# A change to a kernel

A Trainium2 kernel in Tile for eight cores. Each change is traced through the code before it is run; then its result is given, and at the end why.

## The inputs

From the reference program:

~~~python
D_MODEL = 1024
BATCH = 1
SEQ = 256
DEPTH = 1
D_MIX = D_MODEL
N_MIXERS = 4
GROUP_W = D_MIX // N_MIXERS
CONF_KERNEL = 31
CONF_GROUPS = 4
GN_EPS = 1e-5
SCONV_KERNEL = 3
ATT_HEADS = 4
HEAD_DIM = GROUP_W // ATT_HEADS
MOBA_BLOCK = 256
MOBA_TOP_K = 3
Q_BLOCK = 128
LRU_BLOCKS = 4
LRU_BLOCK_W = GROUP_W // LRU_BLOCKS
LRU_CONV = 4
LRU_C = 8.0
D_FF = 4 * D_MODEL
RMS_EPS = 1e-6
CONF_COLS = 2 * GROUP_W
SC_COLS = 3 * GROUP_W
ATT_COLS = 3 * GROUP_W
LRU_COLS = 2 * GROUP_W
IN_COLS = CONF_COLS + SC_COLS + ATT_COLS + LRU_COLS
kernel_name = "hybrid_parallel_groups_moba_rglru_conv"
_drawn_inputs = setup_float32
def setup_float32(seed: int = 0) -> dict:
    key = jax.random.key(0)
    ks = jax.random.split(key, 24)
    f32 = jnp.float32
    def nrm(k, shape, scale):
        return jax.random.normal(k, shape, f32) * scale
    def gain(k, shape):
        return 1.0 + 0.05 * jax.random.normal(k, shape, f32)
    u = jax.random.uniform(ks[20], (DEPTH, GROUP_W), f32, 0.9, 0.999)
    base = u ** (1.0 / LRU_C)
    lru_lam = jnp.log(base) - jnp.log1p(-base)
    return {
        "x": jax.random.normal(ks[0], (BATCH, SEQ, D_MODEL), f32),
        "pre_mix_g": gain(ks[1], (DEPTH, D_MODEL)),
        "w_in": nrm(ks[2], (DEPTH, D_MODEL, IN_COLS), D_MODEL ** -0.5),
        "conf_dw_w": nrm(ks[3], (DEPTH, CONF_KERNEL, GROUP_W), CONF_KERNEL ** -0.5),
        "conf_dw_b": nrm(ks[4], (DEPTH, GROUP_W), 0.02),
        "conf_gn_g": gain(ks[5], (DEPTH, GROUP_W)),
        "conf_gn_b": nrm(ks[6], (DEPTH, GROUP_W), 0.02),
        "sconv_w": nrm(ks[7], (DEPTH, SCONV_KERNEL, GROUP_W), SCONV_KERNEL ** -0.5),
        "lru_conv_w": nrm(ks[8], (DEPTH, LRU_CONV, GROUP_W), LRU_CONV ** -0.5),
        "lru_conv_b": nrm(ks[9], (DEPTH, GROUP_W), 0.02),
        "lru_wa": nrm(ks[10], (DEPTH, LRU_BLOCKS, LRU_BLOCK_W, LRU_BLOCK_W), LRU_BLOCK_W ** -0.5),
        "lru_ba": nrm(ks[11], (DEPTH, GROUP_W), 0.02),
        "lru_wx": nrm(ks[12], (DEPTH, LRU_BLOCKS, LRU_BLOCK_W, LRU_BLOCK_W), LRU_BLOCK_W ** -0.5),
        "lru_bx": nrm(ks[13], (DEPTH, GROUP_W), 0.02),
        "lru_lam": lru_lam,
        "w_out": nrm(ks[14], (DEPTH, D_MIX, D_MODEL), D_MIX ** -0.5),
        "post_mix_g": gain(ks[15], (DEPTH, D_MODEL)),
        "pre_mlp_g": gain(ks[16], (DEPTH, D_MODEL)),
        "mlp_w1": nrm(ks[17], (DEPTH, D_MODEL, D_FF), D_MODEL ** -0.5),
        "mlp_w2": nrm(ks[18], (DEPTH, D_FF, D_MODEL), D_FF ** -0.5),
        "post_mlp_g": gain(ks[19], (DEPTH, D_MODEL)),
    }
def setup_float32(seed=0):
    import zlib
    import numpy as np
    out = dict(_drawn_inputs(seed))
    spreads = {}
    factors = {'conf_dw_b': 3.614, 'conf_gn_b': 7.267, 'lru_ba': 59.076, 'lru_bx': 35.296}
    for name, (base, spread) in spreads.items():
        noise = np.random.default_rng([zlib.crc32(name.encode()), seed]).standard_normal(out[name].shape)
        drawn = base * np.exp(spread * noise) if base else spread * noise
        out[name] = __import__('jax').numpy.asarray(drawn.astype(out[name].dtype))
    for name, factor in factors.items():
        out[name] = (out[name] * factor).astype(out[name].dtype)
    return out
def setup_inputs():
    return {k: jnp.asarray(v).astype(jnp.bfloat16) for k, v in setup_float32(0).items()}
~~~

## The kernel

This version passes the check below.

~~~python
import concourse.bass as bass
from concourse import mybir
from concourse.libnrt import ArmIdentity
E = mybir.EngineType
AF = mybir.ActivationFunctionType
OP = mybir.AluOpType
AX = mybir.AxisListType
BF = mybir.dt.bfloat16
F32 = mybir.dt.float32
GROUPS = [list(range(8))]
_RANK = [ArmIdentity(k, n=128).logical % 8 for k in range(128)]
ALIKE = [x for x in range(1, 128) if all(_RANK[k] == _RANK[k ^ x] for k in range(128))]
ARM_ENGINES = [E.PE, E.DVE, E.Activation, E.Pool, E.SP]
NEG = -1.0e30
LN1P = [.9999964239, -.4998741238, .3317990258, -.2407338084, .1676540711, -.0953293897, .0360884937, -.0064535442]
def input_shard_spec():
    a8 = ("core_a", "core_b", "hbm")
    g4 = ("core_a", "core_b")
    vec = (None, g4)
    return {
        "w_in": (None, None, "hbm"),
        "conf_dw_w": (None, None, g4), "conf_dw_b": vec, "conf_gn_g": vec, "conf_gn_b": vec,
        "sconv_w": (None, None, g4), "lru_conv_w": (None, None, g4), "lru_conv_b": vec,
        "lru_wa": (None, g4, None, None), "lru_ba": vec, "lru_wx": (None, g4, None, None),
        "lru_bx": vec, "lru_lam": vec,
        "mlp_w1": (None, None, a8), "mlp_w2": (None, a8, None),
    }
def kernel(tc, ins, outs):
    nc = tc.nc
    V, S, P, T, SY = nc.vector, nc.scalar, nc.gpsimd, nc.tensor, nc.sync
    x = ins["x"][0]
    w_in = ins["w_in"][0]
    with tc.sbuf_pool(name="sb", bufs=1) as sb, tc.psum_pool(name="ps", bufs=1) as pp:
        def st(name, shape, dt=BF):
            return sb.tile(shape, dt, name=name)
        bank = [pp.tile([128, 512], F32, name=f"bank{i}") for i in range(8)]
        def pbf(i):
            return bank[i][:].bitcast(BF)
        xt = st("xt", [128, 2, 1024])
        wt = st("wt", [128, 8, 320])
        wo = st("wo", [128, 8, 1024])
        w1 = st("w1", [128, 8, 512])
        w2 = st("w2", [128, 4, 1024])
        hT = st("hT", [128, 8, 256])
        sqj = st("sqj", [128, 1024])
        sqk = st("sqk", [128, 1024])
        ident = st("ident", [128, 128])
        ones = st("ones", [128, 256])
        tri = st("tri", [128, 128])
        rows = st("rows", [8, 128])
        gcol = st("gcol", [128, 8], F32)
        ss = st("ss", [128, 2], F32)
        mhalf = st("mhalf", [128, 2], F32)
        ss2 = st("ss2", [128, 2], F32)
        rst = st("rst", [128, 2], F32)
        diag = st("diag", [128, 2, 128])
        rbc = st("rbc", [128, 256], F32)
        y = st("y", [128, 256])
        yr = st("yr", [128, 8, 32])
        xres = st("xres", [128, 256])
        xg = st("xg", [128, 256])
        gpm = st("gpm", [128, 256], F32)
        gpl = st("gpl", [128, 256], F32)
        gpo = st("gpo", [128, 256], F32)
        gp2 = st("gp2", [128, 256], F32)
        gall = st("gall", [4, 3, 256])
        gsel = st("gsel", [4, 128])
        msel = st("msel", [128, 32], F32)
        bsel = st("bsel", [128, 128])
        rsel = st("rsel", [128, 2, 32])
        epsn = st("epsn", [128, 1], F32)
        crow = st("crow", [64, 64])
        crov = st("crov", [8, 64])
        crol = st("crol", [8, 64])
        vcol = st("vcol", [128, 16], F32)
        lamc = st("lamc", [64, 1])
        ln_ = st("ln_", [64, 8], F32)
        ccol = st("ccol", [128, 64], F32)
        ctap = st("ctap", [128, 32])
        cmat = st("cmat", [128, 64])
        hsel = st("hsel", [128, 2])
        lconv = st("lconv", [128, 16, 64])
        sdiag = st("sdiag", [128, 3, 64])
        ua = st("ua", [128, 256])
        ub = st("ub", [128, 256])
        uc = st("uc", [128, 256])
        zb = st("zb", [128, 288])
        th = st("th", [128, 256])
        sq = st("sq", [128, 128])
        bc = st("bc", [128, 4], F32)
        gv = st("gv", [128, 2], F32)
        gr = st("gr", [128, 2], F32)
        f0 = st("f0", [128, 128], F32)
        f1 = st("f1", [128, 128], F32)
        f2 = st("f2", [128, 128], F32)
        f3 = st("f3", [128, 128], F32)
        f4 = st("f4", [128, 128], F32)
        f5 = st("f5", [128, 128], F32)
        h0 = st("h0", [128, 128], F32)
        hc = st("hc", [128, 1], F32)
        tr = st("tr", [128, 128])
        ti = st("ti", [128, 128])
        xc = st("xc", [128, 128])
        gs = st("gs", [128, 128])
        g1 = st("g1", [128, 128])
        g2 = st("g2", [128, 128])
        g3 = st("g3", [128, 128])
        gg = st("gg", [128, 128])
        wld = st("wld", [64, 2, 64])
        wab = st("wab", [128, 2, 128])
        qa = st("qa", [128, 256])
        ka = st("ka", [128, 256])
        pe_ = st("pexp", [128, 384])
        pt = st("ptT", [128, 384])
        vv = st("vv", [128, 2, 64])
        nm = st("nm", [128, 2], F32)
        sm = st("sm", [128, 2], F32)
        rsm = st("rsm", [128, 2], F32)
        sp = st("sp", [128, 4], F32)
        gate = st("gate", [128, 16])
        dmy = st("dmy", [128, 2], F32)
        def warm(n, w=256):
            for _ in range(n):
                T.matmul(bank[7][:, 0:w], lhsT=ones[:, 0:128], rhs=ones[:, 0:w], start=True, stop=True)
        with tc.manual_schedule(engines={E.PE, E.DVE, E.Activation, E.Pool, E.SP}):
            V.memset(ones[:], 1.0)
            V.memset(crow[:], 0.0)
            V.memset(crov[:], 0.0)
            V.memset(crol[:], 0.0)
            V.memset(dmy[:], 1.0)
            V.memset(epsn[:], 1e-6)
            V.memset(mhalf[:], -0.5)
            V.memset(zb[:], 0.0)
            SY.dma_start(out=xt[:, 0, :], in_=x[0:128, :])
            S.dma_start(out=xt[:, 1, :], in_=x[128:256, :])
            P.dma_start(out=rows[:], in_=ins["pre_mix_g"][0].rearrange("(k p) -> k p", p=128))
            S.dma_start(out=crow[0:31, :], in_=ins["conf_dw_w"][0])
            S.activation(dmy[:, 0:1], dmy[:, 0:1], AF.Exp)
            pid = SY.partition_id()
            wk = w_in.rearrange("(k p) f -> p k f", p=128)
            wtv = wt[:].rearrange("p k (i f) -> p k i f", i=5)
            base = (pid // 2) * 64
            first = base + (pid % 2) * 768
            second = base + (1 - pid % 2) * 768
            for i, off in enumerate((first, first + 256, second, second + 256, base + 512)):
                SY.dma_start(out=wtv[:, :, i], in_=wk[:, :, bass.ds(off, 64)])
            P.affine_select(out=ident[:], in_=ones[:, 0:128], pattern=[[-1, 128]], compare_op=OP.is_equal,
                            fill=0.0, base=0, channel_multiplier=1)
            P.dma_start(out=lamc[:], in_=ins["lru_lam"][0].unsqueeze(1))
            P.dma_start(out=crow[32:36, :], in_=ins["lru_conv_w"][0])
            for i, nme in enumerate(["lru_conv_b", "lru_ba", "lru_bx"]):
                P.dma_start(out=crol[i:i + 1, :], in_=ins[nme][:, :])
            P.dma_start(out=wld[:, 0, :], in_=ins["lru_wa"][0, 0])
            P.dma_start(out=wld[:, 1, :], in_=ins["lru_wx"][0, 0])
            for i, nme in enumerate(["conf_dw_b", "conf_gn_g", "conf_gn_b"]):
                SY.dma_start(out=crov[i:i + 1, :], in_=ins[nme][:, :])
            SY.dma_start(out=crov[4:7, :], in_=ins["sconv_w"][0])
            for i, nme in enumerate(["post_mix_g", "pre_mlp_g", "post_mlp_g"]):
                SY.dma_start(out=gall[:, i, :], in_=ins[nme][0].rearrange("(j f) -> j f", j=4))
            wov = ins["w_out"][0].rearrange("(s m g c) d -> s m g c d", s=2, m=2, g=4)
            for g_ in range(4):
                for s_ in range(2):
                    SY.dma_start(out=wo[0:64, 2 * g_ + s_, :], in_=wov[s_, 0, g_])
                    SY.dma_start(out=wo[64:128, 2 * g_ + s_, :], in_=wov[s_, 1, g_])
            for j in range(4):
                V.tensor_copy(gsel[:, 32 * j:32 * j + 32], ident[0:4, j:j + 1].to_broadcast([4, 32]))
            warm(12)
            T.transpose(pbf(5)[:, 0:8], rows[:], ident[0:8, 0:8])
            for aid in tc.SwitchCoreId([E.PE, E.DVE, E.Activation, E.Pool], n=128, alike=ALIKE):
                r = aid.logical % 8
                g, kind = r // 2, r % 2
                def vcols(src):
                    for hh in range(2):
                        T.transpose(pbf(6)[hh * 64:hh * 64 + 64, 512:520], src[:], ident[0:8, 0:8])
                    V.tensor_copy(vcol[:, 0:8], pbf(6)[:, 512:520])
                if kind == 0:
                    V.memset(cmat[:], -1.0 / 64)
                    V.memset(hsel[:], 0.0)
                    V.memset(ctap[:], 0.0)
                    V.memset(hsel[0:64, 0:1], 1.0 / 64)
                    V.memset(hsel[64:128, 1:2], 1.0 / 64)
                    V.tensor_tensor(cmat[0:64, :], cmat[0:64, :], ident[0:64, 0:64], op=OP.add)
                    V.tensor_tensor(cmat[64:128, :], cmat[64:128, :], ident[64:128, 64:128], op=OP.add)
                else:
                    V.memset(wab[:], 0.0)
                    S.activation(ln_[:, 0:1], lamc[:], AF.Abs)
                    S.activation(ln_[:, 1:2], ln_[:, 0:1], AF.Exp, scale=-1.0)
                    P.tensor_scalar(ln_[:, 2:3], ln_[:, 1:2], LN1P[7], LN1P[6], op0=OP.mult, op1=OP.add)
                    for a_ in LN1P[5::-1]:
                        P.tensor_scalar(ln_[:, 2:3], ln_[:, 2:3], ln_[:, 1:2], a_, op0=OP.mult, op1=OP.add)
                    P.tensor_scalar(ln_[:, 3:4], lamc[:], -1.0, 0.0, op0=OP.mult, op1=OP.max)
                for t in range(2):
                    V.scalar_tensor_tensor(sqk[:, 0:512], xt[:, t, 0:512], 1.0, xt[:, t, 0:512], op0=OP.mult, op1=OP.mult,
                                           accum_out=ss[:, t:t + 1])
                    S.activation(sqj[:, 0:512], xt[:, t, 512:1024], AF.Square, accum_out=ss2[:, t:t + 1])
                for t in range(2):
                    for k in range(8):
                        b, o = k // 4, (k % 4) * 256
                        T.transpose(pbf(b)[:, o + t * 128:o + t * 128 + 128], xt[:, t, k * 128:(k + 1) * 128], ident[:])
                V.tensor_tensor(ss[:], ss[:], ss2[:], op=OP.add)
                V.tensor_copy(gcol[:], pbf(5)[:, 0:8])
                V.tensor_scalar(rst[:], ss[:], 1.0 / 1024, 1e-6, op0=OP.mult, op1=OP.add)
                P.tensor_tensor(rst[:], rst[:], mhalf[:], op=OP.pow)
                for k in range(4):
                    V.tensor_scalar(hT[:, k, :], pbf(0)[:, k * 256:k * 256 + 256], gcol[:, k:k + 1], None, op0=OP.mult)
                    S.activation(hT[:, 4 + k, :], pbf(1)[:, k * 256:k * 256 + 256], AF.Copy, scale=gcol[:, 4 + k:5 + k])
                for hh in range(2):
                    T.transpose(pbf(6)[hh * 64:hh * 64 + 64, 0:64], crow[:], ident[0:64, 0:64])
                for j in range(4):
                    T.matmul(bank[7][32 * j:32 * j + 32, 256:512], lhsT=ident[:, 32 * (r % 4):32 * (r % 4) + 32],
                             rhs=xt[:, r // 4, 256 * j:256 * j + 256], start=True, stop=True, tile_position=(0, 32 * j))
                psA, psB, ps3 = bank[2][:, 0:256], bank[3][:, 0:256], bank[4][64:128, 0:256]
                if kind == 1:
                    vcols(crol)
                for k in (0, 4, 1, 5, 2, 6, 3, 7):
                    T.matmul(psA, lhsT=wt[:, k, 0:128], rhs=hT[:, k, :], start=k == 0, stop=k == 7)
                for t in range(2):
                    V.tensor_scalar(diag[:, t, :], ident[:], rst[:, t:t + 1], None, op0=OP.mult)
                for t in range(2):
                    T.matmul(bank[5][:, t * 128:t * 128 + 128], lhsT=ones[:, 0:128], rhs=diag[:, t, :], start=True, stop=True)
                V.tensor_copy(ccol[:], pbf(6)[:, 0:64])
                if kind == 1:
                    for hh in range(2):
                        q = slice(hh * 64, hh * 64 + 64)
                        V.tensor_copy(wab[q, :, q], wld[:])
                    V.tensor_scalar(bc[:, 0:2], vcol[:, 1:3], 0.5, None, op0=OP.mult)
                S.copy(rbc[:], bank[5][:, 0:256])
                if kind == 0:
                    V.tensor_scalar(ctap[0:64, 0:31], ccol[0:64, 0:31], 0.5, None, op0=OP.mult)
                    V.tensor_scalar(ctap[64:128, 0:30], ccol[64:128, 1:31], 0.5, None, op0=OP.mult)
                    tapv = ctap[:].rearrange("p (i two) -> p i two", two=2)
                    for hf in range(2):
                        P.tensor_tensor(lconv[:, 8 * hf:8 * hf + 8, :], cmat[:].unsqueeze(1).to_broadcast([128, 8, 64]),
                                        tapv[:, 8 * hf:8 * hf + 8, 0:1].to_broadcast([128, 8, 64]), op=OP.mult)
                    V.tensor_tensor(ua[:], psA, rbc[:], op=OP.mult)
                    S.activation(th[0:64, :], ua[64:128, :], AF.Tanh, scale=0.5)
                    for k in range(8):
                        T.matmul(psB, lhsT=wt[:, k, 128:256], rhs=hT[:, k, :], start=k == 0, stop=k == 7)
                    V.scalar_tensor_tensor(zb[0:64, 30:286], th[0:64, :], 1.0, ua[0:64, :], op0=OP.add, op1=OP.mult)
                    V.tensor_copy(zb[64:128, 29:285], zb[0:64, 30:286])
                    for k in range(4):
                        T.matmul(ps3, lhsT=wt[:, k, 256:320], rhs=hT[:, k, :], start=k == 0, stop=False)
                    vcols(crov)
                    V.tensor_copy(sq[0:64, 0:1], vcol[0:64, 0:1])
                    V.tensor_scalar(bc[:, 1:3], vcol[:, 1:3], 0.5, None, op0=OP.mult)
                    psc = bank[0][:, 0:128]
                    for hh in range(2):
                        T.matmul(bank[6][hh * 64:hh * 64 + 64, 300:301], lhsT=cmat[0:64, :], rhs=sq[0:64, 0:1],
                                 start=True, stop=True)
                    V.tensor_tensor(ub[64:128, :], psB[0:64, :], rbc[0:64, :], op=OP.mult)
                    V.tensor_tensor(uc[64:128, :], psB[64:128, :], rbc[64:128, :], op=OP.mult)
                    V.tensor_tensor(th[64:128, :], ub[64:128, :], uc[64:128, :], op=OP.mult)
                    for i in range(3):
                        V.tensor_scalar(sdiag[64:128, i, :], ident[64:128, 64:128], vcol[64:128, 4 + i:5 + i],
                                        None, op0=OP.mult)
                    V.tensor_copy(bc[:, 0:1], bank[6][:, 300:301])
                    for i in range(16):
                        for hh in range(2):
                            T.matmul(bank[0][hh * 64:hh * 64 + 64, 0:128], lhsT=lconv[:, i, :],
                                     rhs=zb[:, 2 * i + 128 * hh:2 * i + 128 * hh + 128], start=i == 0, stop=i == 15)
                    for k in range(4, 8):
                        T.matmul(ps3, lhsT=wt[:, k, 256:320], rhs=hT[:, k, :], start=False, stop=k == 7)
                    S.activation(sq[:], psc, AF.Square, bias=bc[:, 0:1])
                    S.activation(f1[:], psc, AF.Identity, bias=bc[:, 0:1])
                    T.matmul(bank[1][:, 0:2], lhsT=sq[:], rhs=hsel[:], start=True, stop=True)
                    V.tensor_scalar(gv[:], bank[1][:, 0:2], 1e-5, None, op0=OP.add)
                    P.tensor_tensor(gr[:], gv[:], mhalf[:], op=OP.pow)
                    pss = bank[6][64:128, 0:256]
                    T.matmul(pss, lhsT=sdiag[64:128, 2, :], rhs=th[64:128, :], start=True, stop=False)
                    T.matmul(bank[6][64:128, 1:256], lhsT=sdiag[64:128, 1, :], rhs=th[64:128, 0:255], start=False, stop=False)
                    T.matmul(bank[6][64:128, 2:256], lhsT=sdiag[64:128, 0, :], rhs=th[64:128, 0:254], start=False, stop=True)
                    V.tensor_tensor(ub[64:128, :], ps3, rbc[64:128, :], op=OP.mult)
                    V.tensor_scalar(diag[:, 0, :], ident[:], gr[:, 0:1], None, op0=OP.mult)
                    S.activation(diag[:, 1, :], ident[:], AF.Copy, scale=gr[:, 1:2])
                    for hh in range(2):
                        T.matmul(bank[5][hh * 64:hh * 64 + 64, 0:128], lhsT=ones[:, 0:64], rhs=diag[:, hh, :],
                                 start=True, stop=True)
                    V.tensor_tensor(y[64:128, :], pss, ub[64:128, :], op=OP.mult)
                    V.tensor_tensor(f2[:], f1[:], bank[5][:, 0:128], op=OP.mult)
                    S.activation(f3[:], f2[:], AF.Tanh, scale=bc[:, 1:2], bias=bc[:, 2:3])
                    V.tensor_scalar(f4[:], f2[:], bc[:, 1:2], bc[:, 2:3], op0=OP.mult, op1=OP.add)
                    for hh in range(2):
                        q = slice(hh * 64, hh * 64 + 64)
                        V.scalar_tensor_tensor(y[0:64, hh * 128:hh * 128 + 128], f3[q, :], 1.0, f4[q, :],
                                               op0=OP.add, op1=OP.mult)
                    S.activation(dmy[:, 1:2], dmy[:, 1:2], AF.Sqrt)
                else:
                    for i in range(2):
                        V.tensor_scalar(lconv[0:64, i, :], ident[0:64, 0:64], ccol[0:64, 32 + 2 * i:33 + 2 * i],
                                        None, op0=OP.mult)
                        V.tensor_scalar(lconv[64:128, i, :], ident[64:128, 64:128], ccol[64:128, 33 + 2 * i:34 + 2 * i],
                                        None, op0=OP.mult)
                    V.tensor_scalar(ln_[:, 4:5], ln_[:, 2:3], ln_[:, 1:2], ln_[:, 3:4], op0=OP.mult, op1=OP.add)
                    for hh in range(2):
                        q = slice(hh * 64, hh * 64 + 64)
                        V.tensor_scalar(sp[q, 0:1], ln_[:, 4:5], 4.0, None, op0=OP.mult)
                        V.tensor_scalar(sp[q, 1:2], ln_[:, 4:5], -4.0, None, op0=OP.mult)
                    P.memset(tri[:], 0.0)
                    P.affine_select(out=tri[:], in_=tri[:], pattern=[[-1, 128]], compare_op=OP.is_ge,
                                    fill=NEG, base=0, channel_multiplier=1)
                    P.memset(qa[64:65, :], 2.0 ** (-2.0 * (g + 1)))
                    P.iota(ka[64:65, :], pattern=[[1, 256]], base=0, channel_multiplier=0,
                           allow_small_or_imprecise_dtypes=True)
                    V.tensor_tensor(zb[0:64, 3:259], psA[0:64, :], rbc[0:64, :], op=OP.mult)
                    V.tensor_copy(zb[64:128, 2:258], zb[0:64, 3:259])
                    for hh in range(2):
                        V.tensor_tensor(gs[hh * 64:hh * 64 + 64, :], psA[64:128, hh * 128:hh * 128 + 128],
                                        rbc[64:128, hh * 128:hh * 128 + 128], op=OP.mult)
                    for k in range(4):
                        T.matmul(psB, lhsT=wt[:, k, 128:256], rhs=hT[:, k, :], start=k == 0, stop=k == 7)
                    for hh in range(2):
                        for i in range(2):
                            T.matmul(bank[6][hh * 64:hh * 64 + 64, 128:256], lhsT=lconv[:, i, :],
                                     rhs=zb[:, 2 * i + 128 * hh:2 * i + 128 * hh + 128], start=i == 0, stop=i == 1)
                    S.activation(xc[:], bank[6][:, 128:256], AF.Identity, bias=vcol[:, 0:1])
                    for k in range(4, 8):
                        T.matmul(psB, lhsT=wt[:, k, 128:256], rhs=hT[:, k, :], start=k == 0, stop=k == 7)
                    T.matmul(bank[7][:, 0:128], lhsT=wab[:, 0, :], rhs=xc[:], start=True, stop=True)
                    T.matmul(bank[5][:, 256:384], lhsT=wab[:, 1, :], rhs=xc[:], start=True, stop=True)
                    S.activation(tr[:], bank[7][:, 0:128], AF.Tanh, scale=0.5, bias=bc[:, 0:1])
                    S.activation(f0[:], tr[:], AF.Exp, scale=sp[:, 1:2], bias=sp[:, 1:2])
                    S.activation(f1[:], tr[:], AF.Tanh, scale=sp[:, 0:1], bias=sp[:, 0:1])
                    S.activation(ti[:], bank[5][:, 256:384], AF.Tanh, scale=0.5, bias=bc[:, 1:2])
                    P.tensor_tensor(g1[:], gs[:], gs[:], op=OP.mult)
                    P.tensor_scalar(g1[:], g1[:], 0.044715, 1.0, op0=OP.mult, op1=OP.add)
                    P.tensor_tensor(g2[:], g1[:], gs[:], op=OP.mult)
                    V.scalar_tensor_tensor(qa[0:64, :], psB[0:64, :], 0.125, rbc[0:64, :], op0=OP.mult, op1=OP.mult)
                    V.tensor_tensor(ka[0:64, :], psB[64:128, :], rbc[64:128, :], op=OP.mult)
                    s0, s1 = bank[0][:, 0:128], bank[1][:, 0:256]
                    T.matmul(s0, lhsT=qa[0:65, 0:128], rhs=ka[0:65, 0:128], start=True, stop=False)
                    T.matmul(s1, lhsT=qa[0:65, 128:256], rhs=ka[0:65, :], start=True, stop=False)
                    T.matmul(s0, lhsT=ident[:], rhs=tri[:], start=False, stop=True)
                    T.matmul(bank[1][:, 128:256], lhsT=ident[:], rhs=tri[:], start=False, stop=True)
                    for t in range(2):
                        for k in range(8):
                            T.matmul(bank[4][:, t * 64:t * 64 + 64], lhsT=hT[:, k, t * 128:t * 128 + 128],
                                     rhs=wt[:, k, 256:320], start=k == 0, stop=k == 7)
                    V.scalar_tensor_tensor(f5[:], ti[:], 1.0, xc[:], op0=OP.add, op1=OP.mult)
                    V.tensor_reduce(nm[:, 0:1], s0, axis=AX.X, op=OP.max, negate=True)
                    V.tensor_reduce(nm[:, 1:2], s1, axis=AX.X, op=OP.max, negate=True)
                    V.tensor_tensor(f2[:], f0[:], f0[:], op=OP.mult)
                    V.scalar_tensor_tensor(f3[:], f2[:], 1.0, f1[:], op0=OP.add, op1=OP.mult)
                    S.activation(g3[:], g2[:], AF.Tanh, scale=0.7978845608028654)
                    S.activation(pe_[:, 0:128], s0, AF.Exp, bias=nm[:, 0:1], accum_out=sm[:, 0:1])
                    S.activation(pe_[:, 128:384], s1, AF.Exp, bias=nm[:, 1:2], accum_out=sm[:, 1:2])
                    S.activation(f4[:], f3[:], AF.Sqrt, scale=0.25)
                    for t in range(2):
                        V.tensor_scalar(vv[:, t, :], bank[4][:, t * 64:t * 64 + 64], rst[:, t:t + 1], None, op0=OP.mult)
                    V.reciprocal(rsm[:], sm[:])
                    V.tensor_scalar(pe_[:, 0:128], pe_[:, 0:128], rsm[:, 0:1], None, op0=OP.mult)
                    V.tensor_scalar(pe_[:, 128:384], pe_[:, 128:384], rsm[:, 1:2], None, op0=OP.mult)
                    for t in range(3):
                        T.transpose(pbf(2)[:, t * 128:t * 128 + 128], pe_[:, t * 128:t * 128 + 128], ident[:])
                    V.scalar_tensor_tensor(gg[:], g3[:], 1.0, gs[:], op0=OP.add, op1=OP.mult)
                    V.tensor_copy(pt[:], pbf(2)[:, 0:384])
                    pso = bank[3][0:64, 0:256]
                    T.matmul(pso, lhsT=vv[:, 0, :], rhs=pt[:, 0:256], start=True, stop=False)
                    T.matmul(bank[3][0:64, 128:256], lhsT=vv[:, 1, :], rhs=pt[:, 256:384], start=False, stop=True)
                    V.tensor_tensor(f2[:], f4[:], f5[:], op=OP.mult)
                    V.tensor_tensor_scan(h0[0:64, :], f0[0:64, :], f2[0:64, :], 0.0, op0=OP.mult, op1=OP.add)
                    V.tensor_copy(hc[64:128, :], h0[0:64, 127:128])
                    V.tensor_tensor_scan(h0[64:128, :], f0[64:128, :], f2[64:128, :], hc[64:128, :], op0=OP.mult, op1=OP.add)
                    S.copy(y[0:64, :], pso)
                    for hh in range(2):
                        q = slice(hh * 64, hh * 64 + 64)
                        V.scalar_tensor_tensor(y[64:128, hh * 128:hh * 128 + 128], h0[q, :], 0.5, gg[q, :],
                                               op0=OP.mult, op1=OP.mult)
            with tc.collective(replica_groups=GROUPS, shared_outs=[yr[:]], sems=1) as cc:
                (s1_,) = cc.sems
                inc = cc.remote_dma_broadcast_einops(yr[:], y[:], remote_sem=s1_, rearrange="R p (S t) -> S p R t")
                cc.wait_inc(s1_, inc, acquire=[yr[:]])
            w1v = ins["mlp_w1"][0].rearrange("(k p) f -> p k f", p=128)
            w2v = ins["mlp_w2"][0].rearrange("(k p) f -> p k f", p=128)
            SY.dma_start(out=gate[:, 0:8], in_=y[:, 248:256])
            for k in (0, 2, 4, 6, 1, 3, 5, 7):
                SY.dma_start(out=w1[:, k, :], in_=w1v[:, k, :])
            for k in range(2):
                SY.dma_start(out=w2[:, k, :], in_=w2v[:, k, :])
            S.copy(xres[:], bank[7][:, 256:512])
            for i, dst in enumerate([gpm, gpl, gpo]):
                T.matmul(bank[1 + i][:, 0:256], lhsT=gsel[:], rhs=gall[:, i, :], start=True, stop=True)
                S.copy(dst[:], bank[1 + i][:, 0:256])
            V.tensor_tensor(gp2[:], gpm[:], gpl[:], op=OP.mult)
            V.tensor_reduce(msel[:], ident[:].rearrange("p (a q) -> p q a", q=32), axis=AX.X, op=OP.add)
            V.tensor_scalar(bsel[:].rearrange("p (a q) -> p a q", q=32), msel[:].unsqueeze(1).to_broadcast([128, 4, 32]),
                            1.0 / 1024, None, op0=OP.mult)
            V.tensor_tensor(xg[:], xres[:], gpl[:], op=OP.mult)
            psy = bank[0][:, 0:256]
            warm(5)
            for k in range(8):
                for j in range(4):
                    T.matmul(bank[0][32 * j:32 * j + 32, 0:256], lhsT=yr[:, k, :], rhs=wo[:, k, 256 * j:256 * j + 256],
                             start=k == 0, stop=k == 7, tile_position=(0, 32 * j))
            n1 = st("n1", [128, 4])
            n2 = st("n2", [128, 4], F32)
            junk = st("junk", [128, 256])
            junk2 = st("junk2", [128, 256])
            x2 = st("x2", [128, 256], F32)
            yg = st("yg", [128, 256], F32)
            yg2 = st("yg2", [128, 256], F32)
            h2 = st("h2", [128, 256])
            h2T = st("h2T", [128, 2, 128])
            ag = [st(f"ag{c}", [128, 8, 128]) for c in range(2)]
            rl = st("rl", [128, 4, 256])
            aT = st("aT", [128, 4, 256])
            part = st("part", [128, 2, 1024])
            red = [st(f"red{t}", [128, n]) for t, n in enumerate((1024, 512, 512))]
            zg = st("zg", [128, 256], F32)
            ov = st("ov", [128, 256])
            oall = st("oall", [128, 8, 256])
            with nc.allow_low_precision(reason="quarter sums in bf16"):
                S.activation(junk[:], psy, AF.Square, accum_out=n1[:, 0:1])
            V.tensor_tensor(yg2[:], psy, gp2[:], op=OP.mult)
            warm(2)
            T.matmul(bank[1][:, 0:1], lhsT=bsel[:], rhs=n1[:, 0:1], start=True, stop=True)
            warm(6)
            S.activation(n2[:, 0:1], bank[1][:, 0:1], AF.Sqrt, bias=epsn[:])
            V.reciprocal(n2[:, 0:1], n2[:, 0:1])
            V.scalar_tensor_tensor(h2[:], yg2[:], n2[:, 0:1], xg[:], op0=OP.mult, op1=OP.add)
            for c in range(2):
                T.transpose(pbf(3 - c)[:, 0:128], h2[:, c * 128:c * 128 + 128], ident[:])
                if c == 0:
                    V.tensor_copy(h2T[:, c, :], pbf(3 - c)[:, 0:128])
                else:
                    S.copy(h2T[:, c, :], pbf(3 - c)[:, 0:128])
            with tc.collective(replica_groups=GROUPS, shared_outs=[ag[0][:], ag[1][:]], sems=2) as cc:
                incs = [cc.remote_dma_broadcast_einops(ag[c][:], h2T[:, c, :], remote_sem=cc.sems[c],
                                                       repeat="R p f -> S p R f") for c in range(2)]
                for c in range(2):
                    cc.wait_inc(cc.sems[c], incs[c], acquire=[ag[c][:]])
            SY.dma_start(out=gate[:, 8:16], in_=h2T[:, 1, 120:128])
            for k in range(2, 4):
                SY.dma_start(out=w2[:, k, :], in_=w2v[:, k, :])
            V.memset(rsel[:], 0.0)
            with nc.allow_low_precision(reason="sums of a single one"):
                for t in range(2):
                    V.tensor_reduce(rsel[:, t, 16 * t:16 * t + 16], ident[:].rearrange("p (a q) -> p q a", q=16),
                                    axis=AX.X, op=OP.add)
            V.tensor_tensor(yg[:], psy, gpm[:], op=OP.mult)
            V.scalar_tensor_tensor(x2[:], yg[:], n2[:, 0:1], xres[:], op0=OP.mult, op1=OP.add)
            with nc.allow_low_precision(reason="quarter sums in bf16"):
                S.activation(junk2[:], x2[:], AF.Square, accum_out=n1[:, 1:2])
            warm(14)
            for c in range(2):
                for m in range(4):
                    for j in range(4):
                        T.matmul(bank[4 + m][:, 0:256] if m < 3 else bank[3][:, 0:256],
                                 lhsT=w1[:, 2 * j + c, m * 128:m * 128 + 128],
                                 rhs=ag[c][:].rearrange("p s (j t q) -> p j t s q", j=4, t=2)[:, j],
                                 start=c == 0 and j == 0, stop=c == 1 and j == 3)
                    if c == 1:
                        pm = bank[4 + m][:, 0:256] if m < 3 else bank[3][:, 0:256]
                        S.activation(rl[:, m, :], pm, AF.Relu)
                        V.tensor_tensor(aT[:, m, :], rl[:, m, :], rl[:, m, :], op=OP.mult)
            T.matmul(bank[7][:, 300:301], lhsT=bsel[:], rhs=n1[:, 1:2], start=True, stop=True)
            V.tensor_scalar(n2[:, 1:2], bank[7][:, 300:301], 1e-6, None, op0=OP.add)
            V.scalar_tensor_tensor(n2[:, 2:3], n2[:, 1:2], 1e-6, n2[:, 1:2], op0=OP.mult, op1=OP.mult)
            with tc.collective(replica_groups=GROUPS, shared_outs=[red[0][:], red[1][:], red[2][:]], sems=3) as cc:
                incs = []
                for t, n, b in ((0, 0, 0), (0, 1, 1), (1, 0, 4), (1, 1, 5)):
                    if t == 0 and n == 0:
                        for m in range(4):
                            for n_ in range(2):
                                T.matmul(bank[n_][:], lhsT=aT[:, m, 0:128], rhs=w2[:, m, n_ * 512:n_ * 512 + 512],
                                         start=m == 0, stop=m == 3)
                    elif t == 1:
                        for m in range(4):
                            T.matmul(bank[b][:], lhsT=aT[:, m, 128:256], rhs=w2[:, m, n * 512:n * 512 + 512],
                                     start=m == 0, stop=m == 3)
                    if n == 0:
                        V.tensor_copy(part[:, t, 0:512], bank[b][:])
                    else:
                        S.copy(part[:, t, 512:1024], bank[b][:])
                    if (t, n) == (0, 1):
                        incs.append(cc.remote_dma_broadcast_einops(red[0][:], part[:, 0, :], remote_sem=cc.sems[0],
                                                                   rearrange="R (S p) c -> S (R p) c"))
                    elif t == 1:
                        incs.append(cc.remote_dma_broadcast_einops(red[1 + n][:], part[:, 1, n * 512:n * 512 + 512],
                                                                   remote_sem=cc.sems[1 + n],
                                                                   rearrange="R (S p) c -> S (R p) c"))
                for i in range(3):
                    cc.wait_inc(cc.sems[i], incs[i], acquire=[red[i][:]])
            for i, (t, js) in enumerate(((0, (0, 1, 2, 3)), (1, (0, 1)), (1, (2, 3)))):
                for j in js:
                    T.matmul(bank[6][32 * j:32 * j + 32, 0:256], lhsT=rsel[:, t, :],
                             rhs=red[i][:, 256 * (j - js[0]):256 * (j - js[0]) + 256],
                             start=t == 0, stop=t == 1, tile_position=(0, 32 * j))
            psz = bank[6][:, 0:256]
            with nc.allow_low_precision(reason="quarter sums in bf16"):
                S.activation(junk[:], psz, AF.Square, accum_out=n1[:, 2:3])
            V.tensor_tensor(zg[:], psz, gpo[:], op=OP.mult)
            T.matmul(bank[2][:, 0:1], lhsT=bsel[:], rhs=n1[:, 2:3], start=True, stop=True)
            S.activation(n2[:, 3:4], bank[2][:, 0:1], AF.Sqrt, bias=n2[:, 2:3])
            V.reciprocal(n2[:, 3:4], n2[:, 3:4])
            V.scalar_tensor_tensor(ov[:], zg[:], n2[:, 3:4], x2[:], op0=OP.mult, op1=OP.add)
            with tc.collective(replica_groups=GROUPS, shared_outs=[oall[:]], sems=1) as cc:
                (s4_,) = cc.sems
                inc = cc.remote_dma_broadcast_einops(oall[:], ov[:], remote_sem=s4_, repeat="R p f -> S p R f")
                cc.wait_inc(s4_, inc, acquire=[oall[:]])
            out = outs[0][0].rearrange("(r t) (j f) -> j t r f", r=8, j=4)
            for j in range(4):
                (SY if j % 2 == 0 else S).dma_start(out=out[j], in_=oall[32 * j:32 * j + 32])
~~~

## The check

Each version is built for the chip and then run in the instruction-level simulator with its race detector on. The run must end, and the outputs must be finite and agree with the reference within bounds. A version can fail by a data race, a semaphore race, a deadlock, NaN or inf, wrong values, a read of memory that it has not written, or a refusal by the build. The simulator fills memory that was never written with NaN and refuses most reads of bytes that still belong to an earlier tile. Tile gives a tile its slot at its first write; tiles of one tag take their slots in the order in which the code first writes them, while other ready work may be reordered; a deadlock over slots is found when the kernel is built.

## Change 1, to the kernel above

~~~diff
--- before.py
+++ after.py
@@ -150,8 +150,8 @@
             P.dma_start(out=crow[32:36, :], in_=ins["lru_conv_w"][0])
             for i, nme in enumerate(["lru_conv_b", "lru_ba", "lru_bx"]):
                 P.dma_start(out=crol[i:i + 1, :], in_=ins[nme][:, :])
-            P.dma_start(out=wld[:, 0, :], in_=ins["lru_wa"][0, 0])
-            P.dma_start(out=wld[:, 1, :], in_=ins["lru_wx"][0, 0])
+            SY.dma_start(out=wld[:, 0, :], in_=ins["lru_wa"][0, 0])
+            SY.dma_start(out=wld[:, 1, :], in_=ins["lru_wx"][0, 0])
             for i, nme in enumerate(["conf_dw_b", "conf_gn_g", "conf_gn_b"]):
                 SY.dma_start(out=crov[i:i + 1, :], in_=ins[nme][:, :])
             SY.dma_start(out=crov[4:7, :], in_=ins["sconv_w"][0])
@@ -165,7 +165,6 @@
             for j in range(4):
                 V.tensor_copy(gsel[:, 32 * j:32 * j + 32], ident[0:4, j:j + 1].to_broadcast([4, 32]))
             warm(12)
-            T.transpose(pbf(5)[:, 0:8], rows[:], ident[0:8, 0:8])
             for aid in tc.SwitchCoreId([E.PE, E.DVE, E.Activation, E.Pool], n=128, alike=ALIKE):
                 r = aid.logical % 8
                 g, kind = r // 2, r % 2
@@ -183,18 +182,14 @@
                     V.tensor_tensor(cmat[64:128, :], cmat[64:128, :], ident[64:128, 64:128], op=OP.add)
                 else:
                     V.memset(wab[:], 0.0)
-                    S.activation(ln_[:, 0:1], lamc[:], AF.Abs)
-                    S.activation(ln_[:, 1:2], ln_[:, 0:1], AF.Exp, scale=-1.0)
-                    P.tensor_scalar(ln_[:, 2:3], ln_[:, 1:2], LN1P[7], LN1P[6], op0=OP.mult, op1=OP.add)
-                    for a_ in LN1P[5::-1]:
-                        P.tensor_scalar(ln_[:, 2:3], ln_[:, 2:3], ln_[:, 1:2], a_, op0=OP.mult, op1=OP.add)
-                    P.tensor_scalar(ln_[:, 3:4], lamc[:], -1.0, 0.0, op0=OP.mult, op1=OP.max)
                 for t in range(2):
                     V.scalar_tensor_tensor(sqk[:, 0:512], xt[:, t, 0:512], 1.0, xt[:, t, 0:512], op0=OP.mult, op1=OP.mult,
                                            accum_out=ss[:, t:t + 1])
                     S.activation(sqj[:, 0:512], xt[:, t, 512:1024], AF.Square, accum_out=ss2[:, t:t + 1])
                 for t in range(2):
-                    for k in range(8):
+                    if t == 1:
+                        T.transpose(pbf(5)[:, 0:8], rows[:], ident[0:8, 0:8])
+                    for k in (0, 4, 1, 5, 2, 6, 3, 7):
                         b, o = k // 4, (k % 4) * 256
                         T.transpose(pbf(b)[:, o + t * 128:o + t * 128 + 128], xt[:, t, k * 128:(k + 1) * 128], ident[:])
                 V.tensor_tensor(ss[:], ss[:], ss2[:], op=OP.add)
@@ -206,24 +201,28 @@
                     S.activation(hT[:, 4 + k, :], pbf(1)[:, k * 256:k * 256 + 256], AF.Copy, scale=gcol[:, 4 + k:5 + k])
                 for hh in range(2):
                     T.transpose(pbf(6)[hh * 64:hh * 64 + 64, 0:64], crow[:], ident[0:64, 0:64])
+                if kind == 1:
+                    S.activation(ln_[:, 0:1], lamc[:], AF.Abs)
+                    S.activation(ln_[:, 1:2], ln_[:, 0:1], AF.Exp, scale=-1.0)
+                    P.tensor_scalar(ln_[:, 2:3], ln_[:, 1:2], LN1P[7], LN1P[6], op0=OP.mult, op1=OP.add)
+                    for a_ in LN1P[5::-1]:
+                        P.tensor_scalar(ln_[:, 2:3], ln_[:, 2:3], ln_[:, 1:2], a_, op0=OP.mult, op1=OP.add)
+                    P.tensor_scalar(ln_[:, 3:4], lamc[:], -1.0, 0.0, op0=OP.mult, op1=OP.max)
                 for j in range(4):
                     T.matmul(bank[7][32 * j:32 * j + 32, 256:512], lhsT=ident[:, 32 * (r % 4):32 * (r % 4) + 32],
                              rhs=xt[:, r // 4, 256 * j:256 * j + 256], start=True, stop=True, tile_position=(0, 32 * j))
                 psA, psB, ps3 = bank[2][:, 0:256], bank[3][:, 0:256], bank[4][64:128, 0:256]
+                for t in range(2):
+                    V.tensor_scalar(diag[:, t, :], ident[:], rst[:, t:t + 1], None, op0=OP.mult)
+                V.tensor_copy(ccol[:], pbf(6)[:, 0:64])
+                for i, k in enumerate((0, 4, 1, 5, 2, 6, 3, 7)):
+                    T.matmul(psA, lhsT=wt[:, k, 0:128], rhs=hT[:, k, :], start=i == 0, stop=i == 7)
+                    if i == 5:
+                        for t in range(2):
+                            T.matmul(bank[5][:, t * 128:t * 128 + 128], lhsT=ones[:, 0:128], rhs=diag[:, t, :],
+                                     start=True, stop=True)
                 if kind == 1:
                     vcols(crol)
-                for k in (0, 4, 1, 5, 2, 6, 3, 7):
-                    T.matmul(psA, lhsT=wt[:, k, 0:128], rhs=hT[:, k, :], start=k == 0, stop=k == 7)
-                for t in range(2):
-                    V.tensor_scalar(diag[:, t, :], ident[:], rst[:, t:t + 1], None, op0=OP.mult)
-                for t in range(2):
-                    T.matmul(bank[5][:, t * 128:t * 128 + 128], lhsT=ones[:, 0:128], rhs=diag[:, t, :], start=True, stop=True)
-                V.tensor_copy(ccol[:], pbf(6)[:, 0:64])
-                if kind == 1:
-                    for hh in range(2):
-                        q = slice(hh * 64, hh * 64 + 64)
-                        V.tensor_copy(wab[q, :, q], wld[:])
-                    V.tensor_scalar(bc[:, 0:2], vcol[:, 1:3], 0.5, None, op0=OP.mult)
                 S.copy(rbc[:], bank[5][:, 0:256])
                 if kind == 0:
                     V.tensor_scalar(ctap[0:64, 0:31], ccol[0:64, 0:31], 0.5, None, op0=OP.mult)
@@ -290,11 +289,6 @@
                                         None, op0=OP.mult)
                         V.tensor_scalar(lconv[64:128, i, :], ident[64:128, 64:128], ccol[64:128, 33 + 2 * i:34 + 2 * i],
                                         None, op0=OP.mult)
-                    V.tensor_scalar(ln_[:, 4:5], ln_[:, 2:3], ln_[:, 1:2], ln_[:, 3:4], op0=OP.mult, op1=OP.add)
-                    for hh in range(2):
-                        q = slice(hh * 64, hh * 64 + 64)
-                        V.tensor_scalar(sp[q, 0:1], ln_[:, 4:5], 4.0, None, op0=OP.mult)
-                        V.tensor_scalar(sp[q, 1:2], ln_[:, 4:5], -4.0, None, op0=OP.mult)
                     P.memset(tri[:], 0.0)
                     P.affine_select(out=tri[:], in_=tri[:], pattern=[[-1, 128]], compare_op=OP.is_ge,
                                     fill=NEG, base=0, channel_multiplier=1)
@@ -304,6 +298,10 @@
                     V.tensor_tensor(zb[0:64, 3:259], psA[0:64, :], rbc[0:64, :], op=OP.mult)
                     V.tensor_copy(zb[64:128, 2:258], zb[0:64, 3:259])
                     for hh in range(2):
+                        q = slice(hh * 64, hh * 64 + 64)
+                        V.tensor_copy(wab[q, :, q], wld[:])
+                    V.tensor_scalar(bc[:, 0:2], vcol[:, 1:3], 0.5, None, op0=OP.mult)
+                    for hh in range(2):
                         V.tensor_tensor(gs[hh * 64:hh * 64 + 64, :], psA[64:128, hh * 128:hh * 128 + 128],
                                         rbc[64:128, hh * 128:hh * 128 + 128], op=OP.mult)
                     for k in range(4):
@@ -316,16 +314,21 @@
                     for k in range(4, 8):
                         T.matmul(psB, lhsT=wt[:, k, 128:256], rhs=hT[:, k, :], start=k == 0, stop=k == 7)
                     T.matmul(bank[7][:, 0:128], lhsT=wab[:, 0, :], rhs=xc[:], start=True, stop=True)
-                    T.matmul(bank[5][:, 256:384], lhsT=wab[:, 1, :], rhs=xc[:], start=True, stop=True)
+                    T.matmul(bank[7][:, 128:256], lhsT=wab[:, 1, :], rhs=xc[:], start=True, stop=True)
+                    V.scalar_tensor_tensor(qa[0:64, :], psB[0:64, :], 0.125, rbc[0:64, :], op0=OP.mult, op1=OP.mult)
+                    V.tensor_tensor(ka[0:64, :], psB[64:128, :], rbc[64:128, :], op=OP.mult)
+                    V.tensor_scalar(ln_[:, 4:5], ln_[:, 2:3], ln_[:, 1:2], ln_[:, 3:4], op0=OP.mult, op1=OP.add)
+                    for hh in range(2):
+                        q = slice(hh * 64, hh * 64 + 64)
+                        V.tensor_scalar(sp[q, 0:1], ln_[:, 4:5], 4.0, None, op0=OP.mult)
                     S.activation(tr[:], bank[7][:, 0:128], AF.Tanh, scale=0.5, bias=bc[:, 0:1])
-                    S.activation(f0[:], tr[:], AF.Exp, scale=sp[:, 1:2], bias=sp[:, 1:2])
-                    S.activation(f1[:], tr[:], AF.Tanh, scale=sp[:, 0:1], bias=sp[:, 0:1])
-                    S.activation(ti[:], bank[5][:, 256:384], AF.Tanh, scale=0.5, bias=bc[:, 1:2])
+                    S.activation(ti[:], bank[7][:, 128:256], AF.Tanh, scale=0.5, bias=bc[:, 1:2])
+                    V.tensor_scalar(h0[:], tr[:], 1.0, sp[:, 0:1], op0=OP.add, op1=OP.mult)
+                    S.activation(f1[:], h0[:], AF.Tanh)
+                    S.activation(f0[:], h0[:], AF.Exp, scale=-1.0)
                     P.tensor_tensor(g1[:], gs[:], gs[:], op=OP.mult)
                     P.tensor_scalar(g1[:], g1[:], 0.044715, 1.0, op0=OP.mult, op1=OP.add)
                     P.tensor_tensor(g2[:], g1[:], gs[:], op=OP.mult)
-                    V.scalar_tensor_tensor(qa[0:64, :], psB[0:64, :], 0.125, rbc[0:64, :], op0=OP.mult, op1=OP.mult)
-                    V.tensor_tensor(ka[0:64, :], psB[64:128, :], rbc[64:128, :], op=OP.mult)
                     s0, s1 = bank[0][:, 0:128], bank[1][:, 0:256]
                     T.matmul(s0, lhsT=qa[0:65, 0:128], rhs=ka[0:65, 0:128], start=True, stop=False)
                     T.matmul(s1, lhsT=qa[0:65, 128:256], rhs=ka[0:65, :], start=True, stop=False)
~~~

### Trace

1. The diff, hunk by hunk.
 - The two `wld` loads move from the Pool queue to SP.
 - The `rows` transpose into bank 5 leaves the common code and enters the arms of `SwitchCoreId`, between the t = 0 and t = 1 `xt` transposes, whose k order becomes 0,4,1,5,2,6,3,7.
 - For kind 1, the `ln_` chain (ScalarE Abs and Exp, Pool polynomial) moves after the `hT` writes and the `crow` transposes.
 - `diag` and `ccol` move ahead of the psA matmuls, the bank 5 broadcast goes inside the psA loop at i == 5, and `vcols(crol)` goes after that loop.
 - The `wab` copies and `bc[:, 0:2]` move after `zb`.
 - The `ln_[:, 4:5]` and `sp` writes move later, and `sp[:, 1:2]` disappears.
 - The second gate matmul goes from bank 5 columns 256:384 to bank 7 columns 128:256.
 - `qa` and `ka` move earlier, and `h0` becomes the argument of `f1` and `f0`.

2. `wld` on SP. Source `ins["lru_wa"][0, 0]` is 64×64 bf16 after the four-way shard and `wld[:, 0, :]` is [64, 64] bf16, so there is neither a cast nor a transpose, and SP may issue it. The only reader is `V.tensor_copy(wab[q, :, q], wld[:])` in the kind 1 arm. It follows the DMA in program order, and the dependency is recorded from the tile access. `crov` is already loaded on SP and read in only one arm, while `lamc` does the same from Pool. The destinations `wld[:, 0]` and `wld[:, 1]` are disjoint.

3. `rows` transpose. Does every reader of bank 5 still find it? The reader is `V.tensor_copy(gcol[:], pbf(5)[:, 0:8])`, issued after both t loops. PE order is eight `xt` transposes for t = 0, the `rows` transpose, then eight for t = 1, so bank 5 columns 0:8 are written before `gcol` in both arms. The transpose has eight 2-byte outputs at unit step from an aligned start, so the page's pairing rule holds. `ident[0:8, 0:8]` is filled before the switch. `rows` comes from a Pool DMA before the switch, and its wait merely falls inside an arm.

4. `xt` transposes in the new order. k = 0 writes bank 0 at o = 0, k = 4 writes bank 1 at o = 0, k = 1 writes bank 0 at o = 256, and k = 7 is last at bank 1, o = 768. With t adding 128, the largest end is 768 + 128 + 128 = 1024 bf16, one full bank. All sixteen blocks are covered, and a bf16 transpose never accumulates, so order is irrelevant. The `hT` readers on VectorE and ScalarE use banks 0 and 1 respectively, after all sixteen.

5. psA loop. Order: i = 0 is k = 0 with start, i = 3 is k = 5, i = 7 is k = 7 with stop. All eight k appear once, and start falls on the first issued. At i == 5 the two `diag` matmuls write bank 5 with `start=True`. Could their `first_mm` damage psA? psA is in bank 2 and the Trainium skill's PSUM page limits the clear to the bank written, so bank 2's partial sum stands. Within bank 5, the t = 1 matmul clears bits but not the data at columns 0:128, and neither half accumulates.

6. Bank 5 between engines. `gcol` is copied out by VectorE before `diag` is built, and `diag` needs `rst` after Pool's pow. VectorE order is ss add, gcol, rst, four `hT`, `diag`, `ccol`. Pool runs pow before the moved `ln_` operations in kind 1. No wait loops back: `diag` depends on pow, pow on `rst` from VectorE earlier. Matmul i == 5 waits on `diag`, which depends on no matmul of that loop. `ccol` depends on the `crow` transposes, which precede the loop on PE. There is no cycle.

7. `vcols(crol)` after psA. It writes `pbf(6)` columns 512:520, fp32 columns 256:260 of bank 6, while `ccol` reads fp32 columns 0:32 of the same bank. The VectorE copy precedes these transposes in program order, and same-bank pairs of two engines are serialized. `vcol` is then written before its readers `bc` and the `xc` bias. Conv taps `lconv` read `ccol`, also written. In kind 0 `vcols(crov)` is untouched.

8. `ln_` chain. ScalarE writes columns 0 and 1, Pool writes 2 through seven operations and 3, and VectorE reads 1, 2, 3 for column 4. Every producer is still before `V.tensor_scalar(ln_[:, 4:5], ...)`. The first and last trips over `LN1P[5::-1]` use indices 5 and 0, as before. No operand of Pool here is PSUM.

9. `wab` and `bc`. `V.memset(wab[:], 0.0)` stays at the arm's head, and the copies to [0:64, :, 0:64] and [64:128, :, 64:128] follow later on VectorE, before the `wab` matmuls. `bc[:, 0:2]` is read first by `tr`, later. `P.memset(tri)`, `qa[64:65]` and `ka[64:65]` do not touch them.

10. Bank 7 gate matmul. Columns 256:512 of bank 7 hold the selected rows of `x`, read much later by `S.copy(xres[:], bank[7][:, 256:512])`. Do the gate writes at 0:128 and 128:256 lose them? `first_mm` clears bits, not data, and the new range ends at column 256, so they survive. The second gate matmul leaves the first's data likewise. Collision: PE issues both matmuls before `tr` reads 0:128, so is `tr` ordered after the second write to the same bank? The dependency tracking treats any same-bank pair of two engines as ordered, and the write comes first in program order, so `tr` waits for it. `ti` reads next on the same ScalarE. The next PE write to bank 7 is `warm(5)`, ordered after the `xres` read.

11. `h0` arithmetic. Old: `f0 = exp(-4L·tr - 4L)`, `f1 = tanh(4L·tr + 4L)`. New: `h0 = (tr + 1)·4L`, `f1 = tanh(h0)`, `f0 = exp(-h0)`. These agree, with `h0` in fp32. No remaining line reads `sp[:, 1:2]`. `sp[:, 0:1]` is written for both halves before `h0`. A bf16 input, an fp32 immediate and an fp32 [128, 1] pointer are legal on VectorE.

12. `h0` reuse. The scan later writes `h0[0:64]` and `h0[64:128]`, but it reads `f0` and `f2`, and `f2 = f4·f5` descends from `f1`. Both ScalarE readers of `h0` must therefore finish first. The final `y` reads only scan results.

13. `qa` and `ka` read psB after its stop at k == 7 and write rows 0:64. The score matmuls come later on PE. VectorE then waits for `tr` at `h0`. `tr` needs `xc`, `wab`, `bc` and PE, none of which follows `h0` on VectorE, so no cycle forms. `f5` reads `ti` afterwards.

14. Weighing. Every moved read keeps its writer ahead of it, accumulation flags still fall on the first issued matmul, and the formulas are equal. The riskiest new access is bank 7 columns 128:256 beside live columns 256:512. `T.matmul(bank[7][:, 128:256], ...)` ends at 256 and clears only bits, which closes it. The forecast is a pass, with slight residue in waits carried across the switch arms.

Verdict before the run: it passes the check (chance of passing: 88 in 100).

### Result

The version passed the check.

## Why change 1 passed

A near version read memory that it had not written, or went out of bounds:

~~~text
concourse.bass_interp.WorkerFailure: Worker process crashed during simulation: 2 (exit code 1), 4 (exit code 1), 6 (exit code 1), 8 (exit code 1)
Worker 2 raised RuntimeError: Attempt to read data for sbuf tensor ln__146 (id: 44) accessed memory that's uninitialized
(The other workers' errors are in this exception's `raised`, and on stderr.)
~~~

From that version to this one:

~~~diff
--- before.py
+++ after.py
@@ -197,9 +197,4 @@
                 V.tensor_scalar(rst[:], ss[:], 1.0 / 1024, 1e-6, op0=OP.mult, op1=OP.add)
                 P.tensor_tensor(rst[:], rst[:], mhalf[:], op=OP.pow)
-                if kind == 1:
-                    P.tensor_scalar(ln_[:, 2:3], ln_[:, 1:2], LN1P[7], LN1P[6], op0=OP.mult, op1=OP.add)
-                    for a_ in LN1P[5::-1]:
-                        P.tensor_scalar(ln_[:, 2:3], ln_[:, 2:3], ln_[:, 1:2], a_, op0=OP.mult, op1=OP.add)
-                    P.tensor_scalar(ln_[:, 3:4], lamc[:], -1.0, 0.0, op0=OP.mult, op1=OP.max)
                 for k in range(4):
                     V.tensor_scalar(hT[:, k, :], pbf(0)[:, k * 256:k * 256 + 256], gcol[:, k:k + 1], None, op0=OP.mult)
@@ -210,4 +205,8 @@
                     S.activation(ln_[:, 0:1], lamc[:], AF.Abs)
                     S.activation(ln_[:, 1:2], ln_[:, 0:1], AF.Exp, scale=-1.0)
+                    P.tensor_scalar(ln_[:, 2:3], ln_[:, 1:2], LN1P[7], LN1P[6], op0=OP.mult, op1=OP.add)
+                    for a_ in LN1P[5::-1]:
+                        P.tensor_scalar(ln_[:, 2:3], ln_[:, 2:3], ln_[:, 1:2], a_, op0=OP.mult, op1=OP.add)
+                    P.tensor_scalar(ln_[:, 3:4], lamc[:], -1.0, 0.0, op0=OP.mult, op1=OP.max)
                 for j in range(4):
                     T.matmul(bank[7][32 * j:32 * j + 32, 256:512], lhsT=ident[:, 32 * (r % 4):32 * (r % 4) + 32],
~~~

The easiest place to break was the relocated `ln_` chain, which spans three engines. ScalarE writes `ln_[:, 1:2]` in `S.activation(ln_[:, 1:2], ln_[:, 0:1], AF.Exp, scale=-1.0)`. The Pool operation `P.tensor_scalar(ln_[:, 2:3], ln_[:, 1:2], ...)` reads that column, and so do the six that follow. VectorE reads columns 1, 2 and 3 at `ln_[:, 4:5]`. In this version the whole chain stands together: Abs, Exp, polynomial, column 3, and later column 4. Each read is therefore written after its writer, and Tile orders the engines from that.

The near version had the ScalarE pair at its new place, but the Pool block higher up, just after `P.tensor_tensor(rst[:], rst[:], mhalf[:], op=OP.pow)`. Its first line read `ln_[:, 1:2]` above the Exp that fills it. Tile orders a read behind writes that the code has already issued, so nothing made Pool wait for a write that came later. The message names `ln__146` as uninitialized. Workers 2, 4, 6 and 8 crashed, likely the four odd ranks, which are the `kind == 1` arms. The rule comes from the message and the code: a read must stand after its write in program order.

The bank 7 move holds as well: the gate columns end at 256, where the columns read into `xres` start, and `first_mm` clears bits, not data.

On a chip. No chip run of this version is shown, and a pass in the simulator leaves that open.

The trace in hindsight. Step 8 decided it, but only in part. It lists the writers of `ln_` and checks them against the VectorE read at `ln_[:, 4:5]`. It never says that the Exp precedes Pool's first read of `ln_[:, 1:2]`, the very order the near version broke. Step 14 covers it with the general "Every moved read keeps its writer ahead of it", and ranks bank 7 as the riskiest access instead.

Step 12 is false in "The final `y` reads only scan results": the `y[64:128, ...]` line also reads `gg[q, :]`, and `y[0:64, :]` is copied from `pso`. The reuse of `h0` stays safe.

The pass settles, in the simulator, the residue about waits carried across the arms.

To carry over. When a chain that crosses engines is moved to another place, check that every reader moves with its writer: a read placed above its only write in the program gets no wait and finds unwritten memory.
